# A change to a kernel

A Trainium2 kernel in raw Bass. Each change is traced through the code before it is run; then its result is given, and at the end why.

## The inputs

From the reference program:

~~~python
D_MODEL = 1024
BATCH = 1
SEQ = 512
DEPTH = 2
GRID_W = 64
CTX_LEN = 256
EPS = 1e-6
POOL_WINDOWS = (2, 4, 8, 16)
POOL_GROUPS = len(POOL_WINDOWS)
POOL_GROUP_DIM = D_MODEL // 8
POOL_WIDTH = POOL_GROUPS * POOL_GROUP_DIM
SGU_HEADS = 4
SGU_HEAD_DIM = D_MODEL // 8
SGU_WIDTH = SGU_HEADS * SGU_HEAD_DIM
CHUNK = 128
AB_IN = 2 * POOL_WIDTH + 3 * SGU_WIDTH
AB_MIX = POOL_WIDTH + SGU_WIDTH
FNET_HEADS = 4
FNET_HEAD_DIM = D_MODEL // 8
FNET_WIDTH = FNET_HEADS * FNET_HEAD_DIM
MLA_HEADS = 8
QK_NOPE = 64
QK_ROPE = 32
V_DIM = 64
Q_LORA = D_MODEL // 4
KV_LORA = D_MODEL // 8
MLA_WIDTH = MLA_HEADS * V_DIM
CD_IN = 2 * FNET_WIDTH + Q_LORA + KV_LORA + QK_ROPE + MLA_WIDTH
CD_MIX = FNET_WIDTH + MLA_WIDTH
ROPE_AXIS = QK_ROPE // 2
ROPE_BASE = 10000.0
Q_BLOCK = 128
ALPHA = (2 * DEPTH) ** 0.25
BETA = (8 * DEPTH) ** -0.25
N_EVEN = (DEPTH + 1) // 2
N_ODD = DEPTH // 2
CHUNK_2 = 64
HEAD_DIM = 64
N_HEADS_TOTAL = D_MODEL // HEAD_DIM
N_HEADS_B = N_HEADS_TOTAL // 4
def setup_inputs(seed=0):
    out = dict(first_inputs(seed))
    for name, value in second_inputs(seed + 1).items():
        if name != "x":
            out[name + "_2"] = value
    return out
def setup_inputs(seed=0):
    import zlib
    import numpy as np
    out = dict(_drawn_inputs(seed))
    spreads = {}
    factors = {'ctx': 8.0,
     'c_ctx': 5.279,
     'ab_b_mod': 8.0,
     'ab_pool_scale': 8.0,
     'ab_sgu_b': 8.0,
     'cd_b_mod': 8.0,
     'cd_q_norm': 8.0,
     'cd_kv_norm': 8.0,
     'cd_w_q_up': 6.632,
     'diff_lambda_k1_2': 8.0,
     'rel_bias_2': 2.681}
    for name, (base, spread) in spreads.items():
        noise = np.random.default_rng([zlib.crc32(name.encode()), seed]).standard_normal(out[name].shape)
        drawn = base * np.exp(spread * noise) if base else spread * noise
        out[name] = __import__('jax').numpy.asarray(drawn.astype(out[name].dtype))
    for name, factor in factors.items():
        out[name] = (out[name] * factor).astype(out[name].dtype)
    return out
~~~

## The kernel

This version passes the check below. Parts that the changes do not touch are left out, as marked.

~~~python
from contextlib import ExitStack
import math
import numpy as np
import concourse.bass as bass
from concourse import mybir
F32 = mybir.dt.float32
F32R = mybir.dt.float32r
ACT = mybir.ActivationFunctionType
ALU = mybir.AluOpType
AX = mybir.AxisListType
P = 128
D = 1024
KT = D // P
# ... lines 14 to 17 left out
NC = LC // P
# ... lines 19 to 49 left out
class Signal:
    def __init__(self, sem, step=1):
        self.sem, self.step, self.count, self.values = sem, step, 0, {}
    def mark(self, event):
        self.count += self.step
        self.values[event] = self.count
        return self.sem, self.step
    def __getitem__(self, event):
        return self.sem, self.values.get(event, 1)
# ... lines 59 to 77 left out
def weight_plan():
    plan, number = [], {}
    def add(key, *what):
        number[key] = len(plan)
        plan.append(what)
    for ch in range(10):
        add(("ab_in", ch), "ab_w_in", 0, "cols", ch * CW, CW, True)
        if ch > 5:
            w, c0 = LATE_MOD[6 + ch]
            add(("mod", 14 + ch), w, 0, "cols", c0, CW, False)
    for part in ("ab_x", "ab_c"):
        for c in range(4):
            add((part, c), "ab_w_out", 0, "rows", 256 * c, 2, True)
    for ch, (c0, n) in enumerate(CD_CHUNKS):
        add(("cd_in", ch), "cd_w_in", 0, "cols", c0, n, True)
    for c in range(2):
        add(("fnet", c), "cd_fnet_w", 0, "fnet", 256 * c, 256, True)
    for c in range(4):
        add(("cd", c), "cd_w_out", 0, "rows", 256 * c, 2, True)
    for layer in range(DEPTH):
        for f in (1, 2):
            if f == 2:
                for c, (_, pieces) in enumerate(MIX_CHUNKS):
                    add(("mix_in", layer, c), "w_in_2", layer, "pieces", pieces, CW, True)
                for c in range(4):
                    add((("mix", layer), c), "w_out_2", layer, "rows", 256 * c, 2, True)
            for c in range(FF // CW):
                add(("gate", f, layer, c), f"ffn{f}_w_gate_2", layer, "cols", c * CW, CW, True)
                add(("up", f, layer, c), f"ffn{f}_w_up_2", layer, "cols", c * CW, CW, True)
            for c in (*range(FT // 2 - 3), FT // 2 - 2, FT // 2 - 1, FT // 2 - 3):
                add((("ffn", f, layer), c), f"ffn{f}_w_down_2", layer, "rows", 256 * c, 2, True)
    return plan, number
def mix_order():
    order, free, made = [], {"pe": 0.0, "act": 0.0, "dve": 0.0, "pool": 0.0}, {}
    def due(needs):
        return max([made.get(n, 1e9) for n in needs], default=0.0)
# ... lines 114 to 212 left out
    while product or any(heads) or any(streams):
# ... lines 214 to 217 left out
        if ready:
            _, _, what, n = min(ready, key=lambda c: c[1])
# ... lines 220 to 238 left out
def build(nc, A, out):
# ... lines 240 to 244 left out
    with ctx:
        signals = []
        def signal(name, step=1):
            signals.append(Signal(ctx.enter_context(nc.semaphore(name)), step))
            return signals[-1]
        vecs_landed, ident_landed = signal("vectors_landed", 16), signal("ident_landed", 16)
        x_landed, ctx_landed = signal("x_landed", 16), signal("ctx_landed", 16)
        raw_landed = [signal(f"raw_landed_{i}", 16) for i in range(2)]
        mod_landed = [signal(f"mod_w_landed_{i}", 16) for i in range(6)]
        late_landed = [signal(f"late_mod_landed_{i}", 16) for i in range(2)]
        pool_w_landed, sgu_w_landed, sgu_b_landed = (signal(f"{n}_landed", 16) for n in ("pool_w", "sgu_w", "sgu_b"))
        pre_g_landed = signal("pre_g_landed", 16)
        count_landed, post_g_landed = signal("inv_count_landed", 16), signal("post_g_landed", 16)
        g_row_landed, b_row_landed = signal("g_row_landed", 16), signal("b_row_landed", 16)
        dft_d_landed, dft_l_landed, mla_landed = (signal(f"{n}_landed", 16) for n in ("dft_d", "dft_l", "mla"))
        band_landed, stick_landed = signal("band_bias_landed", 16), signal("stick_consts_landed", 16)
        lam_landed, dist_landed = signal("lambda_consts_landed", 16), signal("distances_landed", 16)
        stored = signal("stored", 16)
        psum_full = signal("psum_full")
        w_hi_made, silu_c_made, mod_row_made = signal("w_hi_made"), signal("silu_c_made"), signal("mod_row_made")
        scaled_act, h_hi_made, ab_kept = signal("scaled_by_act"), signal("h_hi_made"), signal("ab_kept")
        gb_silu, gate_row_made, normed = signal("gb_silu_made"), signal("gate_row_made"), signal("normed")
        cd_kept, squared, f_cs_made = signal("cd_kept"), signal("squared"), signal("f_cs_made")
        v_made, k_made, q_made, keys_shared = (signal(n) for n in ("v_made", "k_made", "q_made", "keys_shared"))
        exp_made, probs_turned = signal("exp_made"), signal("probs_turned_by_act")
# ... lines 270 to 275 stand in the diff
        sgu_w_turned, diag_made, v_stats = signal("sgu_w_turned"), signal("gate_diag_made"), signal("v_stats_made")
        v_normed, u_gated_made, mixed = signal("v_normed"), signal("u_gated_made"), signal("mixed")
        biased, residual, kept_dve = signal("variance_biased"), signal("residual_step"), signal("latent_kept_by_dve")
        rope_step, maxed, turned_dve = signal("rope_step"), signal("row_max_made"), signal("probs_turned_by_dve")
        summed, gated, ff_lo_made = signal("reciprocal_made"), signal("up_gated"), signal("ff_lo_made")
        stick_dve = signal("stick_step_dve")
        attn_put, lam_made, weighed = signal("attention_put"), signal("lambda_made"), signal("maps_weighed")
        biased_in, ob_step = signal("scores_biased"), signal("subln_step")
        pool_biased = signal("mean_biased_by_pool")
        consts_set, zeroed, pooled = signal("consts_set"), signal("pool_in_zeroed"), signal("pooled")
        rsqrt_made, ln_made, masked, stick_cut = (signal(n) for n in ("rsqrt_made", "ln_made", "band_masked", "stick_masked"))
# ... lines 287 to 290 left out
        def full(event, n=BANK, off=0):
            return bank(bank_of.get(event, 0), n, off)
        def rows(event, p0, p1, n=BANK, off=0):
            b = bank_of.get(event, 0)
# ... lines 295 to 297 left out
        X = sb(ctx, "X", [P, NT, D])
        main_hi = sb(ctx, "h_hi", [P, KT, L], F32R)
        main_lo = sb(ctx, "h_lo", [P, KT, L], F32R)
# ... lines 301 to 310 left out
        ctx_hi, ctx_lo = sb(ctx_parts, "ctx_hi", [P, KT, LC], F32R), sb(ctx_parts, "ctx_lo", [P, KT, LC], F32R)
# ... lines 312 to 316 left out
        silu_c = sb(first, "silu_c", [P, KT, 32])
# ... lines 318 to 320 left out
        scale1 = sb(first, "one_plus_scale", [P, KT, 2])
# ... lines 322 to 326 left out
        mod_w = [sb(mod_scope, "mod_w", [P, KT, CW]) for _ in range(6)]
# ... lines 328 to 338 left out
        late_w = [t[:, 0:n, :].rearrange("p a b -> p (a b)")[:, 0:KT * CW].rearrange("p (k n) -> p k n", n=CW)
# ... lines 340 to 342 left out
        ab_g, ab_b = sb(ab_tail, "g_row", [P, D]), sb(ab_tail, "b_row", [P, D])
        scale_odd = sb(ab_tail, "one_plus_scale_odd", [P, KT, 2])
        ab_tail.close()
        ctx_scope.close()
        cd = ExitStack()
# ... lines 348 to 376 left out
        cd_g, cd_b = sb(cd_tail, "g_row", [P, D]), sb(cd_tail, "b_row", [P, D])
# ... lines 378 to 427 left out
        def shape_of(c):
            _, _, kind, _, n, _ = PLAN[c]
            return (2, D) if kind == "rows" else (4 if kind == "fnet" else KT, n)
        slot_of, slot_before, last_in, turns = {}, {}, {}, 0
        for key, c in CHUNK.items():
            if PLAN[c][5]:
                spare = key[1] - (FT // 2 if key[0][0] == "ffn" else 4) + 2 if key[0] == "cd" or key[0][0] in ("mix", "ffn") else -1
                slot_of[key] = 2 + spare if spare >= 0 else turns % 2
                turns += spare < 0
                slot_before[key] = last_in.get(slot_of[key])
                last_in[slot_of[key]] = key
        def weights(key):
            nk, n = shape_of(CHUNK[key])
            return [t[:, 0:nk * n].rearrange("p (k n) -> p k n", k=nk) for t in split_tiles(key)]
        def split_tiles(key):
            i = slot_of[key]
            if i < 2:
                return w_split[i]
            if key[0] == "cd":
                return cd_spare[i - 2]
            if key[0][0] == "mix":
                return mix_spare[i - 2]
            return [t[:, 4 * i - 8:4 * i - 4, :].rearrange("p k n -> p (k n)") for t in (ff_hi, ff_lo)]
        def stat(kind, i, a, b):
            t, width, base, n = {"rms": (stats, 3, 0, 4), "turn": (stats, 3, 12, 4), "v": (stats_first, 9, 0, 24),
                                 "ln": (stats_first, 16, 0, 10), "latent": (stats_first, 2, 160, 10), "mla": (stats_first, 4, 180, 16),
                                 "band": (stats_mix, 3, 0, 24), "diff": (stats_mix, 7, 72, 16), "ob": (stats_mix, 8, 184, 4)}[kind]
            return t[:, base + width * (i % n) + a:base + width * (i % n) + b]
        def mods(n):
            return (mod_ab, "ab_b_mod", n) if n < 12 else (mod_cd, "cd_b_mod", n - 12)
        work_order = [("xt", t, h) for t in range(NT + NC) for h in range(2)]
        work_order += [("gate", s, h) for s in range(2) for h in range(2)]
# ... lines 460 to 469 left out
        work_number = {event: i for i, event in enumerate(work_order)}
# ... lines 471 to 491 left out
        def sync_program(sp):
            loaded = [0]
            def raws_to(end):
                while loaded[0] < min(end + 1, len(PLAN)):
# ... lines 496 to 505 left out
                    if c > 1:
                        before = key_of[c - 2]
                        if before[0] == "mod":
                            sp.wait_ge(*psum_full["modp", before[1]])
                        else:
                            sp.wait_ge(*w_lo_made[before])
# ... lines 512 to 528 left out
            sp.dma_start(X[:, :, :], A["x"][0].rearrange("(t p) d -> p t d", p=P)).then_inc(*x_landed.mark("all"))
# ... lines 530 to 559 left out
            sp.dma_start(ab_g[:, :], A["ab_ln_g"][0].partition_broadcast(P)).then_inc(*g_row_landed.mark("ab"))
            sp.dma_start(ab_b[:, :], A["ab_ln_b"][0].partition_broadcast(P)).then_inc(*b_row_landed.mark("ab"))
# ... lines 562 to 572 left out
            sp.dma_start(cd_g[:, :], A["cd_ln_g"][0].partition_broadcast(P)).then_inc(*g_row_landed.mark("cd"))
            sp.dma_start(cd_b[:, :], A["cd_ln_b"][0].partition_broadcast(P)).then_inc(*b_row_landed.mark("cd"))
# ... lines 575 to 583 left out
            before = None
            for layer in range(DEPTH):
                for s in (("ffn", 1, layer), ("mix", layer), ("ffn", 2, layer)):
                    begin = CHUNK["mix_in", layer, 0] if s[0] == "mix" else CHUNK["gate", s[1], layer, 0]
                    if s[0] == "ffn":
                        raws_to(begin + 4)
                        sp.wait_ge(*residual["scaled", before or "cd", NT - 1])
                        gains(s, layer)
                    if s[0] == "mix":
                        raws_to(begin + 3)
                        sp.wait_ge(*psum_full["y", before, NT - 1])
# ... lines 595 to 598 left out
                        sp.wait_ge(*residual["normed", before, NT - 1])
# ... lines 600 to 607 left out
                    before = s
            raws_to(len(PLAN))
            for t in range(NT):
                sp.wait_ge(*residual["x", before, t])
                sp.dma_start(out[0, t * P:(t + 1) * P, :], X[:, t, :]).then_inc(*stored.mark("all"))
            sp.wait_ge(*stored["all"])
        def tensor_program(pe):
            holder = {}
            rot = Ring(range(8))
            def claim(b, event):
                if b in holder:
                    pe.wait_ge(*freed.get(holder[b], (psum_full.sem, 1)))
# ... lines 620 to 630 left out
            def begin(key):
                pe.wait_ge(*w_lo_made[key])
# ... lines 633 to 673 left out
            def rms_turn(s, t):
                for h in range(2):
                    b = claim(2 * t + h, ("rt", s, t, h))
                    if h == 0:
                        pe.wait_ge(*residual["scaled", s, t])
# ... lines 679 to 694 left out
            def down(s, nk, hi, lo, ready, follow):
                chunks = nk // 2
                last = [chunks - TAIL + c for c in range(TAIL)]
                for c in range(chunks - TAIL):
                    begin((s, c))
                    for i in range(NT):
                        m = down_part(s, nk, hi, lo, c, i, i * P, ready, c == 0)
                    done(m, ("chunk", s, c))
                    end((s, c))
                for i in range(NT):
                    order = last if i or chunks == TAIL else [last[0], last[2], last[3], last[1]]
                    for n, c in enumerate(order):
                        if i == 0:
                            pe.wait_ge(*w_lo_made[s, c])
                        m = down_part(s, nk, hi, lo, c, i, i * P, ready, chunks == TAIL and n == 0)
                        if n == TAIL - 1:
                            done(m, ("y", s, i))
                        elif i == NT - 1:
                            done(m, ("tail", s, c))
                        if i == NT - 1:
                            end((s, c))
                    if i and follow:
                        follow(i - 1)
                rot.at = 0
# ... lines 719 to 839 left out
            def x_follow(i):
                pe.wait_ge(*ln_made["ab_x", i])
                turn("xo", i, X[:, i, :], (2 * i, 2 * i + 1))
            def c_follow(i):
                pe.wait_ge(*ln_made["ab_c", i])
# ... lines 845 to 1009 left out
            def mixing(layer, before):
# ... lines 1011 to 1031 left out
                for step in MIX_ORDER:
# ... lines 1033 to 1038 left out
                    elif kind == "project":
# ... lines 1040 to 1042 left out
                        for k in range(4 * half_, 4 * half_ + 4):
                            m = mm3(bank(b), w[0][:, k, j * P:(j + 1) * P], w[1][:, k, j * P:(j + 1) * P], h_hi[0][:, k, :], h_lo[0][:, k, :],
                                    k == 0, k == KT - 1)
# ... lines 1046 to 1136 left out
                    elif kind == "out":
# ... lines 1138 to 1142 left out
                        m = down_part(s, KT, h_hi, h_lo, c, t, t * P, out_ready, c == 0)
# ... lines 1144 to 1152 left out
            before = "cd"
            for layer in range(DEPTH):
                ffn(1, layer, before, True)
                mixing(layer, ("ffn", 1, layer))
                ffn(2, layer, ("mix", layer), layer + 1 < DEPTH)
                before = ("ffn", 2, layer)
        def scalar_program(act):
            def spare_free(key):
                s = key[0]
# ... lines 1162 to 1165 left out
                else:
                    act.wait_ge(*psum_full["chunk", s, 2 * (slot_of[key] - 2) + 1])
            def split_hi(key):
                c = CHUNK[key]
                nk, n = shape_of(c)
                act.wait_ge(*raw_landed[c % 2][c])
                if slot_of[key] < 2 and slot_before[key]:
                    act.wait_ge(*psum_full["used", slot_before[key]])
                elif slot_of[key] > 1:
                    spare_free(key)
                act.activation(split_tiles(key)[0][:, 0:nk * n], raw[c % 2][:, 0:nk * n], ACT.Copy).then_inc(*w_hi_made.mark(key))
# ... lines 1177 to 1206 left out
                wv = work_tile(event)[:, :].rearrange("p (k n) -> p k n", k=4)
                act.wait_ge(*part_made["sum", event])
                act.activation(tokens(hi, slice(4, 8), off, P), wv, ACT.Copy).then_inc(*h_hi_made.mark(event))
            def split_hi_of(event, o, src, ready):
                act.wait_ge(*ready)
                act.activation(o, src, ACT.Copy).then_inc(*h_hi_made.mark(event))
            def gate_copy(event, s, h):
                copy(gate_rows[:, s, h * BANK:(h + 1) * BANK], event, full(event), gate_row_made)
            def normalize(s, t, tile):
                act.wait_ge(*residual["ln_bias", s, t])
# ... lines 1217 to 1223 stand in the diff
                               accum_out=stat("turn", t, 0, 1)).then_inc(*squared.mark(("turn", s, t)))
            def turn_hi(s, t):
                for h in range(2):
                    event = ("rt", s, t, h)
                    act.wait_ge(*psum_full[event])
                    act.activation(main_hi[:, 4 * h:4 * h + 4, t * P:(t + 1) * P], full(event).rearrange("p (k n) -> p k n", k=4),
                                   ACT.Copy).then_inc(*h_hi_made.mark(event))
            def residual_square(s, t):
                event = ("y", s, t)
                if t:
                    act.wait_ge(*residual["x", s, t - 1])
# ... lines 1235 to 1237 left out
            def down(s, nk, sink, more=True):
                first_chunk, chunks = CHUNK[s, 0], nk // 2
                for c in range(chunks - TAIL):
                    if c:
                        split_at(first_chunk + c + 1)
                for n in range(1, TAIL):
                    split_at(first_chunk + chunks - TAIL + n)
                for i in range(NT):
                    if i == NT - 1:
                        split_at(first_chunk + chunks)
                        split_at(first_chunk + chunks + 1)
                    if s != "cd":
                        sink(i)
                    if more and i:
                        turn_hi(s, i - 1)
                    if s == "cd":
                        sink(i)
                    if more and i < NT - 1:
                        turn_square(s, i)
# ... lines 1257 to 1326 left out
            down_first("ab_x", KT, NT, lambda i: normalize("ab_x", i, X[:, i, :]), x_follow)
            down_first("ab_c", KT, NC, lambda i: normalize("ab_c", i, CTX[:, i, :]), between=lambda c: x_follow(2 + c))
# ... lines 1329 to 1395 left out
            for n in range(len(seq) + 2):
                if n < len(seq):
# ... lines 1398 to 1401 left out
                    b = bank_of.get(("scores", hd, t, 0), 0)
                    act.activation(probs[n % 2][:, :], psum[:, b * BANK:b * BANK + LA], ACT.Exp, bias=stat("mla", n, 1, 2), scale=SC,
                                   accum_out=stat("mla", n, 2, 3)).then_inc(*exp_made.mark(("mla", hd, t)))
                    for r in range(2):
                        freed["scores", hd, t, r] = exp_made["mla", hd, t]
                if 0 <= n - 1 < len(seq):
                    event = ("pturn", *seq[n - 1], 0)
                    if n > 2:
                        act.wait_ge(*psum_full["pv", *seq[n - 3]])
                    copy(probsT[(n - 1) % 2][:, 0:BANK], event, full(event), probs_turned, ("mla", *seq[n - 1]))
                if n < len(seq) and seq[n][0] + 1 < HEADS and seq[n][1] in beside:
                    beside[seq[n][1]](seq[n][0] + 1)
# ... lines 1414 to 1420 stand in the diff
                        sink(half_)
                        if half_ == 0 and n == 0:
                            turn_square(before, 3)
                        if half_ == 0 and n == 1:
                            turn_hi(before, 3)
                        if half_ == 1 and n == 1:
                            split_at(split_after)
            def ffn(f, layer, before, more):
                s = ("ffn", f, layer)
                used = []
                def gate(k, half_, n):
                    event, u = ("gate", s, k, half_), len(used)
# ... lines 1433 to 1438 stand in the diff
                    act.wait_ge(*gated[event])
                    act.activation(ff_hi[:, k, off:off + n], work[used.index((k, half_)) % 3][:, 0:n], ACT.Copy).then_inc(*ff_hi_made.mark(event))
                sinks = [lambda half_, j=j: gate(j, half_, LC) for j in range(2)]
                sinks += [lambda half_, j=j: up(j, half_, *HALVES[half_]) for j in range(2)]
                first_groups(before, sinks, CHUNK["gate", f, layer, 1])
                for c in range(1, FF // CW):
                    split_at(CHUNK["up", f, layer, c])
                    for j in range(2):
                        gate(2 * c + j, 0, L)
                    split_at(CHUNK["up", f, layer, c] + 1)
# ... lines 1449 to 1451 left out
                down(s, FT, lambda i: residual_square(s, i), more)
            def mixing(layer, before):
# ... lines 1454 to 1459 left out
                first_groups(before, sinks, CHUNK["mix_in", layer, 2])
# ... lines 1461 to 1557 left out
        def vector_program(dve):
            def split_lo(key):
                c = CHUNK[key]
                nk, n = shape_of(c)
                hi, lo = split_tiles(key)
                dve.wait_ge(*w_hi_made[key])
                dve.tensor_tensor(lo[:, 0:nk * n], raw[c % 2][:, 0:nk * n], hi[:, 0:nk * n].bitcast(F32),
                                  ALU.subtract).then_inc(*w_lo_made.mark(key))
# ... lines 1566 to 1568 left out
            def split_lo_of(event, o, src, hi):
                dve.wait_ge(*h_hi_made[event])
                dve.tensor_tensor(o, src, hi.bitcast(F32), ALU.subtract).then_inc(*h_lo_made.mark(event))
            def bias_variance(event, a, scale, weight=1.0):
                dve.tensor_scalar(a, a, scale / weight ** 2, EPS / weight ** 2, ALU.mult, ALU.add).then_inc(*biased.mark(event))
            dve.memset(silu_c[:, :, :], 0.0).then_inc(*silu_zeroed.mark("all"))
            dve.wait_ge(*ident_landed["all"])
            dve.tensor_tensor(mod_sum[:, :], ident[:, 0:2], ident[:, 32:34], ALU.add).then_inc(*mod_sum_made.mark("first"))
            dve.wait_ge(*mod_sum_made["first"])
            dve.tensor_tensor(mod_sum[:, :], mod_sum[:, :], ident[:, 64:66], ALU.add).then_inc(*mod_sum_made.mark("all"))
# ... lines 1579 to 1581 left out
            def mod_turn(n):
# ... lines 1583 to 1587 left out
                dve.tensor_tensor(dst[:, 2 * ch:2 * ch + 2, :], full(event, 4).rearrange("p (j s) -> p j s", s=2),
                                  col(name, 2 * ch, 2).unsqueeze(2).broadcast_to([P, 2, 2]), ALU.add).then_inc(*mod_made.mark(n))
                freed[event] = mod_made[n]
            def turn(kind, t, hi, lo, off, scale, shift):
# ... lines 1592 to 1595 left out
                dve.tensor_tensor(wv, full(event).rearrange("p (k n) -> p k n", k=4),
                                  scale[:, 4:8].unsqueeze(2).broadcast_to([P, 4, P]), ALU.mult).then_inc(*part_made.mark(event))
                freed[event] = part_made[event]
                dve.wait_ge(*part_made[event])
                dve.tensor_tensor(wv, wv, shift[:, 4:8].unsqueeze(2).broadcast_to([P, 4, P]), ALU.add).then_inc(*part_made.mark(("sum", event)))
# ... lines 1601 to 1605 left out
            def gate_diags(event, mod, h, s):
                dve.wait_ge(*work_free(event))
                for j in range(4):
                    m = dve.tensor_scalar(work_tile(event)[:, j * P:(j + 1) * P], ident[:, :], mod[:, 16 + 4 * h + j, s:s + 1], None, ALU.mult)
                m.then_inc(*diag_made.mark(event))
            def layer_norm(s, t, tile, grow, g_row):
                event, y = ("y", s, t), psum[:, 2 * t * BANK:(2 * t + 2) * BANK]
                if s == "cd" and t == 0:
                    dve.wait_ge(*gate_row_made["gate_cd", 1])
                elif t == 0:
                    dve.wait_ge(*gate_row_made["gate", 1, 1])
                dve.wait_ge(*psum_full[event])
                i = {"ab_x": 0, "ab_c": 4, "cd": 6}[s] + t
                for h in range(2):
                    w, sl = work_tile(("lnw", s, t, h)), slice(h * BANK, (h + 1) * BANK)
                    dve.wait_ge(*work_free(("lnw", s, t, h)))
                    dve.tensor_tensor(w[:, :], y[:, sl], grow[:, sl], ALU.mult).then_inc(*residual.mark(("gated", s, t, h)))
                    freed["y", s, t, h] = residual["gated", s, t, h]
                    dve.wait_ge(*residual["gated", s, t, h])
                    dve.scalar_tensor_tensor(out=tile[:, sl], in0=tile[:, sl], scalar=ALPHA, in1=w[:, :], op0=ALU.mult,
                                             op1=ALU.add).then_inc(*residual.mark(("lnw", s, t, h)))
                dve.wait_ge(*residual["lnw", s, t, 1])
                for h in range(2):
                    m = dve.bn_stats(stat("ln", i, 6 * h, 6 * h + 6), tile[:, h * BANK:(h + 1) * BANK])
                m.then_inc(*residual.mark(("stats", s, t)))
                dve.wait_ge(*residual["stats", s, t])
# ... lines 1632 to 1637 stand in the diff
                dve.wait_ge(*normed[s, t])
                if t == 0:
                    dve.wait_ge(*g_row_landed[s[0:2]])
                dve.tensor_tensor(tile, tile, g_row[:, :], ALU.mult).then_inc(*residual.mark(("gain", s, t)))
            def turn_scale(s, t):
                if t == 0:
                    dve.wait_ge(*pre_g_landed[s])
                dve.wait_ge(*rsqrt_made["turn", s, t])
                dve.scalar_tensor_tensor(out=wide[1][:, :], in0=X[:, t, :], scalar=stat("turn", t, 2, 3), in1=pre_g[:, :], op0=ALU.mult,
                                         op1=ALU.mult).then_inc(*residual.mark(("scaled", s, t)))
# ... lines 1648 to 1653 left out
            def residual_add(s, t):
# ... lines 1655 to 1657 left out
                dve.wait_ge(*rsqrt_made[event])
                dve.scalar_tensor_tensor(out=w[:, :], in0=y, scalar=stat("rms", t, 2, 3), in1=post_g[:, :], op0=ALU.mult,
                                         op1=ALU.mult).then_inc(*residual.mark(("normed", s, t)))
                for h in range(2):
                    freed["y", s, t, h] = residual["normed", s, t]
                dve.wait_ge(*residual["normed", s, t])
                dve.tensor_tensor(X[:, t, :], X[:, t, :], w[:, :], ALU.add).then_inc(*residual.mark(("x", s, t)))
            def down(s, nk, sink, more=True):
                first_chunk, chunks = CHUNK[s, 0], nk // 2
                for c in range(chunks - TAIL):
                    if c:
                        split_at(first_chunk + c + 1)
                for n in range(1, TAIL):
                    split_at(first_chunk + chunks - TAIL + n)
                for i in range(NT):
                    if more and i:
                        turn_lo(s, i - 1)
                    sink(i)
                    if more and i < NT - 1:
                        turn_scale(s, i)
                    if i == NT - 2:
                        split_at(first_chunk + chunks)
                        split_at(first_chunk + chunks + 1)
# ... lines 1681 to 1698 left out
            dve.tensor_scalar(scale1[:, :, :], mod_ab[:, 8:16, :], 1.0, None, ALU.add).then_inc(*scale_made.mark("ab"))
# ... lines 1700 to 1704 left out
            for ch in range(10):
# ... lines 1706 to 1718 left out
                if ch in (6, 7):
                    for t in range(6):
                        event = ("v", ch, t)
                        dve.wait_ge(*psum_full[event])
                        for j in range(2):
# ... lines 1724 to 1730 left out
                            dve.wait_ge(*rsqrt_made[event, j])
                            hd = 2 * (ch - 6) + j
                            dve.tensor_scalar(v_norm[:, t, hd * P:(hd + 1) * P], ps, stat("v", i, 6, 7), stat("v", i, 8, 9),
                                              ALU.subtract, ALU.mult).then_inc(*v_normed.mark((ch, t, j)))
# ... lines 1735 to 1738 left out
                for j in range(2):
                    g = 2 * (ch % 2) + j
                    n = 8 + 2 * ch + j
                    for r, (off, width) in enumerate(RANGES):
# ... lines 1743 to 1748 left out
                        if ch > 7:
                            event = ("gb", ch, j, r)
                            dve.wait_ge(*gb_silu["ab", ch, j, r])
                            dve.tensor_tensor(u_gated[:, g, off:off + width], u_gated[:, g, off:off + width], work_tile(event)[:, 0:width],
                                              ALU.mult).then_inc(*u_gated_made.mark(event))
# ... lines 1754 to 1759 left out
            for g in range(4):
                for r, (off, n) in enumerate(RANGES):
# ... lines 1762 to 1765 left out
                    dve.scalar_tensor_tensor(out=w, in0=full(event, n), scalar=col("ab_pool_scale", g), in1=silu_ga[:, g, off:off + n],
                                             op0=ALU.mult, op1=ALU.mult).then_inc(*part_made.mark(event))
# ... lines 1768 to 1770 left out
            for hd in range(4):
                for r, (off, n) in enumerate(RANGES):
# ... lines 1773 to 1776 left out
                    dve.tensor_tensor(w, full(event, n), u_gated[:, hd, off:off + n], ALU.mult).then_inc(*part_made.mark(event))
# ... lines 1778 to 1781 left out
            dve.tensor_scalar(scale_odd[:, :, :], mod_cd[:, 8:16, :], 1.0, None, ALU.add).then_inc(*scale_made.mark("cd"))
# ... lines 1783 to 1787 left out
            down_first("ab_x", KT, NT, lambda i: layer_norm("ab_x", i, X[:, i, :], gate_rows[:, 0, :], ab_g), x_follow)
            down_first("ab_c", KT, NC, lambda i: layer_norm("ab_c", i, CTX[:, i, :], gate_rows[:, 1, :], ab_g), between=lambda c: x_follow(2 + c))
            for c in range(NC):
                turn("ct", c, h_hi, h_lo, L + c * P, scale_odd[:, :, 1], mod_cd[:, 0:8, 1])
            def rms_latent(event, i, w, ps, scale):
                dve.wait_ge(*squared[event])
                bias_variance(event, stat("latent", i, 0, 1), scale)
                dve.wait_ge(*rsqrt_made[event])
                return dve.tensor_scalar(w, ps, stat("latent", i, 1, 2), None, ALU.mult)
# ... lines 1797 to 1802 left out
            def turn_q(t):
                event = ("qt", t)
                dve.wait_ge(*psum_full[event])
                for k in range(2):
                    m = dve.tensor_scalar(cqT[:, k, t * P:(t + 1) * P], full(event, P, k * P), col("cd_q_norm", k), None, ALU.mult)
                m.then_inc(*kept_dve.mark(event))
                freed[event] = kept_dve[event]
            def turn_kv(t):
                event = ("kvt", t)
                dve.wait_ge(*psum_full[event])
                dve.tensor_scalar(ckvT[:, t * P:(t + 1) * P], full(event, P), col("cd_kv_norm", 0), None, ALU.mult)
                dve.tensor_copy(krT[0:QK, t * P:(t + 1) * P], rows(event, 0, QK, P, P)).then_inc(*kept_dve.mark(("kvT", t)))
                freed[event] = kept_dve["kvT", t]
            for ch in range(8):
                if ch == 1:
                    dve.wait_ge(*ln_made["ab_x", NT - 1])
# ... lines 1819 to 1838 left out
            def rope(event, tile):
# ... lines 1840 to 1842 left out
                dve.tensor_tensor(w[0:QK, :], rows(event, 0, QK), rope_s[:, :], ALU.mult).then_inc(*rope_step.mark(("sin", event)))
                freed[event] = rope_step["sin", event]
                dve.tensor_tensor(tile, tile, rope_c[:, :], ALU.mult).then_inc(*rope_step.mark(("cos", event)))
                dve.wait_ge(*rope_step["cos", event])
                dve.tensor_tensor(tile, tile, w[0:QK, :], ALU.add).then_inc(*rope_step.mark(event))
# ... lines 1848 to 1853 left out
            for c in range(2):
                split_at(CHUNK["fnet", c] + 1)
                for j in range(2):
# ... lines 1857 to 1860 left out
                    dve.tensor_tensor(work_tile(event)[:, :], full(event), silu_fg[:, g, :], ALU.mult).then_inc(*part_made.mark(event))
# ... lines 1862 to 1867 left out
            for n in range(len(seq) + 2):
                if n < len(seq):
# ... lines 1870 to 1872 left out
                    dve.tensor_reduce(stat("mla", n, 0, 1), psum[:, b * BANK:b * BANK + LA], AX.X, ALU.max).then_inc(*maxed.mark(("raw", event)))
                    dve.wait_ge(*maxed["raw", event])
                    dve.tensor_scalar(stat("mla", n, 1, 2), stat("mla", n, 0, 1), -SC, None, ALU.mult).then_inc(*maxed.mark(("mla", *seq[n])))
# ... lines 1876 to 1884 left out
                if 0 <= n - 2 < len(seq):
# ... lines 1886 to 1889 left out
                    dve.tensor_scalar(o_mla[:, t, hd * 64:(hd + 1) * 64], full(event, 64), stat("mla", n - 2, 3, 4), None,
                                      ALU.mult).then_inc(*attn_put.mark(("mla", hd, t)))
# ... lines 1892 to 1894 left out
            for t in range(NT):
# ... lines 1896 to 1899 left out
                dve.tensor_tensor(wv, full(event).rearrange("p (k n) -> p k n", k=4), silu_dg[:, :, t * P:(t + 1) * P],
                                  ALU.mult).then_inc(*part_made.mark(event))
# ... lines 1902 to 1913 left out
            def ffn(f, layer, before, more):
                s = ("ffn", f, layer)
                used = []
                def up(k, half_, off, n):
# ... lines 1918 to 1921 left out
                    dve.tensor_tensor(w, w, full(event, n), ALU.mult).then_inc(*gated.mark(event))
                    freed[event] = gated[event]
                    dve.wait_ge(*ff_hi_made[event])
                    dve.tensor_tensor(ff_lo[:, k, off:off + n], w, ff_hi[:, k, off:off + n].bitcast(F32), ALU.subtract).then_inc(*ff_lo_made.mark(event))
# ... lines 1926 to 1934 left out
            def mixing(layer, before):
                s = ("mix", layer)
                lam_init = 0.8 - 0.6 * math.exp(-0.3 * layer)
                first_groups(before, [lambda half_: None] * 4, CHUNK["mix_in", layer, 2])
                def lambda_sums():
                    dve.wait_ge(*lam_landed[layer])
                    for i in range(2):
                        dve.tensor_tensor(lam[:, 2 * i, :], lam[:, 2 * i, :], lam[:, 2 * i + 1, :], ALU.mult).then_inc(*lam_made.mark((s, i)))
                        dve.wait_ge(*lam_made[s, i])
                        dve.tensor_reduce(lam_s[:, i:i + 1], lam[:, 2 * i, :], AX.X, ALU.add).then_inc(*lam_made.mark(("sums", s)))
                def minus_lambda():
                    dve.wait_ge(*lam_exp[s])
                    dve.tensor_tensor(lam_s[:, 4:5], lam_s[:, 2:3], lam_s[:, 3:4], ALU.subtract).then_inc(*lam_made.mark(("difference", s)))
                    dve.wait_ge(*lam_made["difference", s])
                    dve.tensor_scalar(lam_s[:, 5:6], lam_s[:, 4:5], -1.0, -lam_init, ALU.mult, ALU.add).then_inc(*lam_made.mark(s))
                    dve.tensor_scalar(sub_g[:, :], sub_g[:, :], 1.0 - lam_init, None, ALU.mult).then_inc(*ob_step.mark(("gain", s)))
                for step in MIX_ORDER:
# ... lines 1952 to 1960 left out
                    elif kind == "band_scores":
# ... lines 1962 to 1973 left out
                        m = dve.tensor_tensor(w[:, width - near:width], full(event, near, width - near), band_bias[:, h, 256 - near:256], ALU.add)
                        if width > near:
                            m = dve.tensor_scalar(w[:, 0:width - near], full(event, width - near), far[:, h:h + 1], None, ALU.add)
# ... lines 1977 to 1979 left out
                        dve.tensor_reduce(stat("band", i, 0, 1), w, AX.X, ALU.max, negate=True).then_inc(*maxed.mark(("a", s, i)))
                    elif kind == "band_values":
# ... lines 1982 to 1987 left out
                        dve.tensor_scalar(o_tok[:, t, h * 64:(h + 1) * 64], full(event, 64), stat("band", i, 2, 3), None,
                                          ALU.mult).then_inc(*attn_put.mark(("a", s, i)))
                        freed[event] = attn_put["a", s, i]
                    elif kind == "diff_scores":
# ... lines 1992 to 1994 left out
                        for mp in range(2):
# ... lines 1996 to 2004 left out
                            dve.scalar_tensor_tensor(out=w, in0=dist[:, L - width:L], scalar=slope, in1=full(event, width), op0=ALU.mult,
                                                     op1=ALU.add).then_inc(*biased_in.mark(event))
                            freed[event] = biased_in[event]
                            dve.wait_ge(*biased_in[event])
                            dve.tensor_reduce(stat("diff", i, mp, mp + 1), w, AX.X, ALU.max, negate=True).then_inc(*maxed.mark(("b", s, i, mp)))
                    elif kind == "diff_weights":
# ... lines 2011 to 2019 left out
                        dve.scalar_tensor_tensor(out=stat("diff", i, 5, 6), in0=stat("diff", i, 4, 5), scalar=lam_s[:, 5:6], in1=stat("diff", i, 2, 3),
                                                 op0=ALU.mult, op1=ALU.mult).then_inc(*weighed.mark(("lambda", s, i)))
                        dve.wait_ge(*weighed["lambda", s, i])
                        dve.scalar_tensor_tensor(out=w0, in0=w1, scalar=stat("diff", i, 5, 6), in1=w0, op0=ALU.mult,
                                                 op1=ALU.add).then_inc(*weighed.mark(("sum", s, i)))
                    elif kind == "stick_abs":
# ... lines 2026 to 2028 left out
                        dve.scalar_tensor_tensor(out=soft[:, :], in0=z[:, :], scalar=-1.0, in1=z[:, :], op0=ALU.mult,
                                                 op1=ALU.min).then_inc(*stick_dve.mark(("abs", s, h)))
                    elif kind == "stick_mask":
# ... lines 2032 to 2034 left out
                        dve.scalar_tensor_tensor(out=soft[:, :], in0=z[:, :], scalar=0.0, in1=soft[:, :], op0=ALU.max,
                                                 op1=ALU.add).then_inc(*stick_dve.mark(("softplus", s, h)))
                    elif kind == "stick_sums":
# ... lines 2038 to 2043 left out
                        dve.tensor_tensor(z[:, o:o + width], z[:, o:o + width], full(event, width), ALU.subtract).then_inc(*stick_dve.mark(("sums", s, h, kt)))
                        freed[event] = stick_dve["sums", s, h, kt]
                    elif kind == "assemble_norm":
# ... lines 2047 to 2054 left out
                        dve.tensor_tensor(squares, ob, ob, ALU.mult).then_inc(*ob_step.mark(("square", s, t)))
                        dve.wait_ge(*ob_step["square", s, t])
                        dve.tensor_reduce(stat("ob", t, 0, 4), squares.rearrange("p (h c) -> p h c", h=4), AX.X,
                                          ALU.add).then_inc(*ob_step.mark(("squares", s, t)))
                        dve.wait_ge(*ob_step["squares", s, t])
                        bias_variance(("ob", s, t), stat("ob", t, 0, 4), 1.0 / 64)
                    elif kind == "assemble_turn":
                        t = step[1]
                        ov = o_tok[:, t, 384:640].rearrange("p (h c) -> p h c", h=4)
                        dve.wait_ge(*rsqrt_made["ob", s, t])
                        dve.tensor_tensor(ov, ov, stat("ob", t, 4, 8).unsqueeze(2).broadcast_to([P, 4, 64]), ALU.mult).then_inc(*ob_step.mark(("normed", s, t)))
                        dve.wait_ge(*ob_step["normed", s, t])
                        dve.tensor_tensor(ov, ov, sub_g[:, :].unsqueeze(1).broadcast_to([P, 4, 64]), ALU.mult).then_inc(*ob_step.mark(("done", s, t)))
# ... lines 2068 to 2089 left out
        def gpsimd_program(pool):
            def rsqrt(event, o, a, n):
                pool.wait_ge(*biased[event])
                pool.tensor_tensor(o, a, half[:, 0:n], ALU.pow).then_inc(*rsqrt_made.mark(event))
# ... lines 2094 to 2098 left out
            for g, window in enumerate(POOL_WINDOWS):
# ... lines 2100 to 2104 left out
                while span < window:
                    width -= span
                    dst = sums[:, side, :]
                    pool.tensor_tensor(dst[:, 0:width], src[:, 0:width], src[:, span:span + width], ALU.add).then_inc(*pooled.mark(("sum", g, span)))
                    pool.wait_ge(*pooled["sum", g, span])
                    src, side, span = dst, 1 - side, 2 * span
                for r, (off, n) in enumerate(RANGES):
                    o, a = PAD_OFF[r] - window // 2, pooled_in[:, g, PAD_OFF[r]:PAD_OFF[r] + n]
                    pool.tensor_tensor(src[:, o:o + n], src[:, o:o + n], inv_cnt[:, off:off + n], ALU.mult).then_inc(*pooled.mark(("mean", g, r)))
                    pool.wait_ge(*pooled["mean", g, r])
                    pool.tensor_tensor(a, src[:, o:o + n], a, ALU.subtract).then_inc(*pooled.mark(g))
            for ch in (6, 7):
                for t in range(6):
# ... lines 2118 to 2126 stand in the diff
                pool.tensor_tensor(tile, tile, b_row[:, :], ALU.add).then_inc(*ln_made.mark((s, t)))
            for t in range(NT):
                layer_norm("ab_x", t, X[:, t, :], ab_b)
            for t in range(NC):
                layer_norm("ab_c", t, CTX[:, t, :], ab_b)
            for kind, n in (("q", NT), ("kv", 6)):
                for t in range(n):
                    i = t + NT * (kind == "kv")
                    rsqrt((kind, t), stat("latent", i, 1, 2), stat("latent", i, 0, 1), 1)
            def mean_rsqrt(event, kind, t, weight=1.0):
                pool.wait_ge(*squared[event])
                pool.tensor_scalar(stat(kind, t, 1, 2), stat(kind, t, 0, 1), 1.0 / weight ** 2, EPS / weight ** 2, ALU.mult,
                                   ALU.add).then_inc(*pool_biased.mark(event))
                pool.wait_ge(*pool_biased[event])
                pool.tensor_tensor(stat(kind, t, 2, 3), stat(kind, t, 1, 2), half[:, 0:1], ALU.pow).then_inc(*rsqrt_made.mark(event))
# ... lines 2142 to 2148 stand in the diff
                    if s[0] == "ffn":
                        before = ("mix", layer) if s[1] == 2 else ("cd" if layer == 0 else ("ffn", 2, layer - 1))
                    mean_rsqrt(("turn", before, 3), "turn", 3)
                    if s[0] == "mix":
                        pool.wait_ge(*band_landed[layer])
                        pool.memset(band_bias[0:64, :, 192:256], NEG).then_inc(*masked.mark(s))
                        for step in MIX_ORDER:
                            if step[0] == "stick_mask":
                                h = step[1]
# ... lines 2158 to 2161 left out
                                for kt in range(NT):
                                    o = STARTS[kt]
                                    pool.tensor_tensor(soft[:, o:o + P], soft[:, o:o + P], strict[:, 0, :], ALU.mult)
                                    pool.tensor_tensor(z[:, o:o + P], z[:, o:o + P], strict[:, 1, :], ALU.add).then_inc(*stick_cut.mark((s, h)))
# ... lines 2166 to 2240 left out
~~~

## The check

Each version is built for the chip and then run in the instruction-level simulator with its race detector on. The run must end, and the outputs must be finite and agree with the reference within bounds. A version can fail by a data race, a semaphore race, a deadlock, NaN or inf, wrong values, a read of memory that it has not written, or a refusal by the build. The simulator fills memory that was never written with NaN and refuses most reads of bytes that still belong to an earlier tile.

## Change 1, to the kernel above

~~~diff
--- before.py
+++ after.py
@@ -270,6 +270,7 @@
         silu_made, ff_hi_made, mix_kept = signal("silu_made"), signal("ff_hi_made"), signal("mix_kept")
         lam_exp, stick_copied, stick_step = signal("lambda_exp_made"), signal("stick_copied"), signal("stick_step_act")
         attn_kept = signal("attention_kept_by_act")
+        ln_put = signal("ln_put")
         mod_sum_made, silu_zeroed = signal("mod_sum_made"), signal("silu_zeroed")
         cols_made, mod_made, w_lo_made = signal("cols_made"), signal("mod_made"), signal("w_lo_made")
         scale_made, part_made, h_lo_made = signal("one_plus_scale_made"), signal("scaled_by_dve"), signal("h_lo_made")
@@ -1217,7 +1218,7 @@
                 i = {"ab_x": 0, "ab_c": 4, "cd": 6}[s] + t
                 act.activation(tile, tile, ACT.Identity, scale=stat("ln", i, 14, 15), bias=stat("ln", i, 15, 16)).then_inc(*normed.mark((s, t)))
             def turn_square(s, t):
-                act.wait_ge(*(ln_made["cd", t] if s == "cd" else residual["x", s, t]))
+                act.wait_ge(*(ln_put[t] if s == "cd" else residual["x", s, t]))
                 if t:
                     act.wait_ge(*psum_full["rt", s, t - 1, 1])
                 act.activation(wide[1][:, :], X[:, t, :], ACT.Square, scale=D ** -0.5,
@@ -1414,7 +1415,7 @@
             for t in range(NT):
                 event = ("attn", t)
                 split_hi_of(event, main_hi[:, 4:8, t * P:(t + 1) * P], work_tile(event)[:, :].rearrange("p (k n) -> p k n", k=4), part_made[event])
-            down("cd", KT, lambda i: normalize("cd", i, X[:, i, :]))
+            down("cd", KT, lambda i: None)
             def first_groups(before, sinks, split_after):
                 for half_ in range(2):
                     for n, sink in enumerate(sinks):
@@ -1433,6 +1434,8 @@
                     used.append((k, half_))
                     if u > 2:
                         act.wait_ge(*ff_lo_made["up", s, *used[u - 3]])
+                    elif before == "cd":
+                        act.wait_ge(*residual[max((e for e in work_order if work_number[e] % 3 == u), key=work_number.get)])
                     copy(work[u % 3][:, 0:n], event, full(event, n), silu_made, func=ACT.Silu)
                 def up(k, half_, off, n):
                     event = ("up", s, k, half_)
@@ -1632,6 +1635,17 @@
                 dve.bn_aggr(stat("ln", i, 12, 14), stat("ln", i, 0, 12)).then_inc(*residual.mark(("aggr", s, t)))
                 dve.wait_ge(*residual["aggr", s, t])
                 bias_variance(("ln", s, t), stat("ln", i, 13, 14), 1.0)
+                if s == "cd":
+                    if t == 0:
+                        dve.wait_ge(*g_row_landed[s])
+                        dve.wait_ge(*b_row_landed[s])
+                    dve.scalar_tensor_tensor(out=tile, in0=tile, scalar=stat("ln", i, 12, 13), in1=g_row[:, :], op0=ALU.subtract,
+                                             op1=ALU.mult).then_inc(*residual.mark(("gain", s, t)))
+                    dve.wait_ge(*residual["gain", s, t])
+                    dve.wait_ge(*rsqrt_made["ln", s, t])
+                    dve.scalar_tensor_tensor(out=tile, in0=tile, scalar=stat("ln", i, 14, 15), in1=cd_b[:, :], op0=ALU.mult,
+                                             op1=ALU.add).then_inc(*ln_put.mark(t))
+                    return
                 dve.wait_ge(*rsqrt_made["ln", s, t])
                 dve.scalar_tensor_tensor(out=stat("ln", i, 15, 16), in0=stat("ln", i, 12, 13), scalar=-1.0, in1=stat("ln", i, 14, 15),
                                          op0=ALU.mult, op1=ALU.mult).then_inc(*residual.mark(("ln_bias", s, t)))
@@ -2118,9 +2132,11 @@
                     for j in range(2):
                         i = 12 * (ch - 6) + 2 * t + j
                         rsqrt((("v", ch, t), j), stat("v", i, 8, 9), stat("v", i, 7, 8), 1)
-            def layer_norm(s, t, tile, b_row):
+            def deviation(s, t):
                 i = {"ab_x": 0, "ab_c": 4, "cd": 6}[s] + t
                 rsqrt(("ln", s, t), stat("ln", i, 14, 15), stat("ln", i, 13, 14), 1)
+            def layer_norm(s, t, tile, b_row):
+                deviation(s, t)
                 if t == 0:
                     pool.wait_ge(*b_row_landed[s[0:2]])
                 pool.wait_ge(*residual["gain", s, t])
@@ -2142,7 +2158,7 @@
             for t in range(NT):
                 if t:
                     mean_rsqrt(("turn", "cd", t - 1), "turn", t - 1)
-                layer_norm("cd", t, X[:, t, :], cd_b)
+                deviation("cd", t)
             for layer in range(DEPTH):
                 for s in (("ffn", 1, layer), ("mix", layer), ("ffn", 2, layer)):
                     before = {"mix": ("ffn", 1, layer)}.get(s[0])
~~~

### Trace

1. The hunks, in the diff's order.
   - One semaphore `ln_put`, step 1.
   - ACT `turn_square`: for "cd" it waits on `ln_put[t]` in place of `ln_made["cd", t]`.
   - ACT `down("cd")`: the sink becomes empty, so four in-place ACTIVATEs on `X[:, i, :]` go, with their waits on `residual["ln_bias", "cd", t]`.
   - ACT `ffn.gate`: for u = 0, 1, 2 with `before == "cd"`, a wait on a `residual` event before the write of `work[u % 3]`.
   - DVE `layer_norm`: for "cd", two `scalar_tensor_tensor` instructions on [128, 1024], reading `cd_g`, `cd_b`, stats columns 12 and 14, then `ln_put.mark(t)`.
   - GpSimd: `deviation` split out; the "cd" loop calls it alone, so the add of `cd_b` and its two kinds of wait go.

2. `ln_put` bookkeeping. DVE marks 0, 1, 2, 3 with values 1, 2, 3, 4, one engine, in order. `signal(...)` appends it to the same list as the others. ACT code is built before the DVE code marks anything, and `__getitem__` gives 1 for an unmarked event. The same holds for `residual["x", s, t]` and every other forward wait, and correct values for those need a counting pass. The lines that run it are left out. `ln_put` is made exactly as its siblings, so it differs in nothing there.

3. Arithmetic. Before: ACT made x·r − mean·r, DVE multiplied by g, GpSimd added b. Now the first instruction gives (x − mean)·g and the second multiplies by r = stat 14 and adds b. The algebra agrees. `bn_aggr` writes 12:14, mean in 12 and variance in 13; `bias_variance` rewrites column 13 only, so column 12 is still the mean. Column 15 is no longer written for "cd"; its readers were the removed ACT normalize and nothing else printed.

4. DVE operands. `tile` is `X[:, t, :]`, [128, 1024] fp32; `g_row` and `cd_b` are [P, D]. Scalars are [P, 1] in SBUF. All inputs start at partition 0, so the Trainium skill's page "VectorE: DVE Perf Modes" has no different-quadrant pair to hang on. Output equals in0 exactly, with no shifted overlap; a two-tensor op has no 2-port mode there.

5. DVE hazards within the engine. That same page warns that a same-engine read after write needs a semaphore.
   - First instruction: reads `tile`, written by the two "lnw" steps. `dve.wait_ge(*residual["lnw", s, t, 1])` stands before the stats, and its value exceeds the one for half 0. It reads column 12 after `dve.wait_ge(*residual["aggr", s, t])`. Closed.
   - Second instruction: reads the first's output after `residual["gain", s, t]`, and column 14 after `rsqrt_made["ln", s, t]`. Closed.
   - Later `turn_scale("cd", t)` reads X again. It waits on `rsqrt_made["turn", "cd", t]`; GpSimd raised that after `squared`, and ACT raised `squared` after `ln_put[t]`. The chain reaches the second instruction's completion.

6. Row vectors. At t = 0 DVE waits `g_row_landed["cd"]` and `b_row_landed["cd"]`. Each semaphore is marked "ab" = 16 then "cd" = 32. Could 32 be met by anything else? Only two DMAs are shown on each and both must finish fully to reach 32. The 16 wait for "ab" was served in the earlier layer norms; the sync lines between the loads are left out and unchanged. `cd_b` is an object of `build`, defined before the programs. The DVE wait now comes earlier, before the rsqrt wait; does the loader need that rsqrt? The old code had the g wait before any later DVE step and the b wait before any "cd" `ln_made`, so no old g load could depend on a later event than `normed["cd", 0]`, and no old b load on a later one than `residual["gain", "cd", 0]`. A load held by either event is not shown in the printed lines.

7. GpSimd order. Trip t = 0: `deviation("cd", 0)`, waiting `biased["ln", "cd", 0]`. Trip 1: `mean_rsqrt(("turn","cd",0))`, then `deviation("cd",1)`. Last: turn 2, deviation 3; then turn 3 in the following loop. DVE order is turn_lo(i−1), layer_norm(i), turn_scale(i). ACT order is turn_hi(i−1), turn_square(i).
   - t = 0: DVE biased → GpSimd rsqrt → DVE `ln_put` = 1 → ACT square → GpSimd turn rsqrt → DVE scaled 0.
   - t = 1: PE transposes tile 0 after `residual["scaled", "cd", 0]`; ACT turn_hi(0); DVE turn_lo(0), layer_norm(1); GpSimd has already passed turn 0. `ln_put` = 2.
   - t = 3: ACT turn_hi(2), DVE layer_norm(3), `ln_put` = 4. The square for 3 is in `first_groups`.
   No cycle so far. The splits at NT − 2 on DVE and NT − 1 on ACT sit where they were: ACT reaches its split after turn_square(2), which needs `ln_put` = 3, raised in DVE's sink(2), ahead of DVE's split.

8. ACT's lost knowledge. The removed wait on `ln_bias` told ACT that DVE had finished reading the work tiles of tile t. Which ACT writes leaned on that? `gate(0, half 0)` writes `work[0]`, and PE may have produced its first half from columns 0 to 255, needing tiles 0 and 1 only. DVE can then still be reading an lnw work tile of tile 3. Does the new wait cover it? `max(... work_number[e] % 3 == u)` picks the last user of the slot. DVE's work tile name is `("lnw", s, t, h)` and `residual.mark(("lnw", s, t, h))` sits on the instruction that reads `w`. The names match. The eight "cd" lnw uses are the last uses printed before the ffn; the last three numbers then cover all residues. The tail of `work_order` is left out, as is `work_tile`; the visible use order supports that reading.

9. Does that wait deadlock? ACT waits in `gate(0,0)` before `turn_square("cd",3)`. The awaited lnw event of tile 3 or 2 needs `y 3`, work slots free, and DVE past turn_lo(2), which needs ACT turn_hi(2), already issued. It precedes the rsqrt wait in layer_norm(3). So DVE supplies it without ACT's square. u = 1 and u = 2 likewise. u = 3 goes to `ff_lo_made`, whose DVE instruction follows everything of "cd". Closed by DVE's program order.

10. Other buffers that ACT writes early.
    - `wide[1]` in turn_square(0): `ln_put[0]` covers DVE, GpSimd's rsqrt and PE through `y 0`, as the old event did. For t > 0 the wait on `psum_full["rt", s, t-1, 1]` remains, so PE has read it.
    - `main_hi` in turn_hi: waits for "rt" of t, which PE issues behind `y` of t; TensorE matmuls complete in order per the Trainium skill's TensorE page. Columns t·128 onward are read by `down_part` of tile t only.
    - `ff_hi` in `up`: waits `gated[event]`, a DVE instruction after the last `cd_b` read, should space be reused.
    - w_split tiles: guarded by "used" events, unchanged.

11. Reuse of `cd_g` and `cd_b` by DMA. Sync waits `residual["scaled", "cd", NT - 1]` before `gains`. This follows `ln_put` = 4 on the chain of step 5, so both rows are dead. GpSimd no longer reads `cd_b`; its later `memset(band_bias...)` keeps its own landing wait.

12. PSUM: `freed["y", s, t, h] = residual["gated", s, t, h]` is untouched. The new instructions touch no bank. The new ACT wait sits before the PSUM read of the gate and only delays it.

13. Remaining users of removed events. No printed line still waits on `normed["cd", t]`, `ln_made["cd", t]` or `residual["ln_bias", "cd", t]`: DVE's waits on `normed` lie past the `return`, and turn_square was moved. A leftover in an omitted line would turn into a wait for 1; none is visible.

14. Weighing. The riskiest access is ACT's `gate` write of `work[0]` beside DVE's lnw reads of tile 3, closed by the added `elif before == "cd"` wait. Next is the second DVE instruction's read of the first's output, closed by `residual["gain", s, t]`. The remaining doubt is in omitted lines, chiefly the tail of `work_order`. The forecast is a pass.

Verdict before the run: it passes the check (chance of passing: 86 in 100).

### Result

The version passed the check. It also gave the right result on a Trainium2 chip.

## Why change 1 passed

A near version failed with a data race:

~~~text
RaceCondition: Single-core race (core 0)
WRITE(work_14) without proper synchronization with prior op WRITE(work_14) which is DVE instruction #626, but this WRITE is only synchronized with DVE instructions through #622.
Prior Instruction I-20065 : DVE TensorTensor wait:S[residual_step]>=60 out=[dt.float32@work_14_set:[[512, 128], [1, 512]]] in=[dt.float32@psum_set+3072:[[4096, 128], [1, 512]], dt.float32@gate_rows_31_set:[[2048, 128], [1, 512]]] op=AluOpType.mult  update:S[residual_step]++1
[cut]
~~~

From that version to this one:

~~~diff
--- before.py
+++ after.py
@@ -1435,4 +1435,6 @@
                     if u > 2:
                         act.wait_ge(*ff_lo_made["up", s, *used[u - 3]])
+                    elif before == "cd":
+                        act.wait_ge(*residual[max((e for e in work_order if work_number[e] % 3 == u), key=work_number.get)])
                     copy(work[u % 3][:, 0:n], event, full(event, n), silu_made, func=ACT.Silu)
                 def up(k, half_, off, n):
~~~

The weak place is ACT's write of `work[u % 3]` in `gate` for the first use, u = 0. Before the change, the sink of `down("cd")` ran `normalize`, whose `act.wait_ge(*residual["ln_bias", s, t])` for tile 3 put ACT behind every DVE use of the work tiles in `layer_norm`. The change empties that sink. The square of tile 3 then comes after the first `sink(half_)`, and the first gate half is 256 columns wide, likely tokens of tiles 0 and 1. ACT could thus reach `gate` while DVE was still on tile 3.

The near version shows this. DVE #626 is a multiply that writes `work_14` from `psum_set+3072`, which is 6 banks of 512: `("gated", "cd", 3, 0)`. The other write knew DVE only through #622. The message is cut before it names that write, but the only lines that differ delay the ACT gate copy, and with them the race is gone, so it is that copy.

The added `elif before == "cd"` waits on the last `residual` event of each slot. DVE marks `("lnw", s, t, h)` on the `scalar_tensor_tensor` that reads `w`, so that wait covers both the write and the read. DVE reaches it before `rsqrt_made["ln", s, t]`. On the way DVE waits on ACT only for steps that ACT issues before `gate`, such as `turn_hi(2)` and the weight splits, among them the two at `i == NT - 1` whose `w_hi_made` DVE awaits at its own `i == NT - 2`. So no cycle forms. The deciding rule, that engines are ordered only through semaphores, is in the Trainium skill's architecture page, and the message reports a breach of it.

The trace in hindsight. The forecast was right. Step 8 decided it: it named the removed `ln_bias` wait as ACT's protection and the added wait as its replacement, and step 9 showed that this wait cannot close a cycle. Step 9 left out that DVE, before tile 3, also waits for ACT's two splits at `i == NT - 1`; ACT issues them before `gate`, so its conclusion stands. Step 8 took the end of `work_order` and the body of `work_tile` from unprinted lines. Step 2 took the order in which the programs are built and any counting pass as given. Step 6 left the loader's waits open. The pass settles that no left-out line still needed a removed event in a way the check catches, and that the loads of `cd_g` and `cd_b` arrive; the stated chip run gave the right result as well.

To carry over. When an engine's in-place step is moved to another engine, list what its removed waits also ordered, above all the reuse of shared scratch tiles by that engine's next phase. Where no other wait covers it, give the first write of each slot a wait on the slot's last reader, and check that this reader does not itself need a step that the waiting engine issues only after that wait.
